# A change to a kernel

A Trainium2 kernel in raw Bass. Each change is traced through the code before it is run; then its result is given, and at the end why.

## The inputs

From the reference program:

~~~python
D_MODEL = 1024
BATCH = 1
SEQ = 512
DEPTH = 1
CHUNK = 64
N_MEM = 256
HEAD_DIM = 64
FOX_HEADS = 8
CHUNK_HEADS = 8
FOX_WIDTH = FOX_HEADS * HEAD_DIM
CHUNK_WIDTH = CHUNK_HEADS * HEAD_DIM
IN_COLS = 3 * FOX_WIDTH + FOX_HEADS + 3 * CHUNK_WIDTH
Q_BLOCK = 128
LEFT_CHUNKS = 8
REL_CLIP = 128
NUM_REL = CHUNK + REL_CLIP
MEM_HEADS = 4
MEM_HEAD_DIM = D_MODEL // MEM_HEADS
D_FF = -(-8 * D_MODEL // 768) * 256
EPS = 1e-6
NEG_INF = -1e30
N_MIXERS = 3
ATTN_GROUPS = ((128, 1), (512, 4), (2048, 16))
ATTN_N_GROUPS = len(ATTN_GROUPS)
ATTN_HEADS_PER_GROUP = 8
ATTN_HEAD_DIM = 64
ATTN_BLOCK = 128
ATTN_GROUP_WIDTH = ATTN_HEADS_PER_GROUP * ATTN_HEAD_DIM
ATTN_IN_WIDTH = ATTN_N_GROUPS * 3 * ATTN_GROUP_WIDTH
CONV_CHANNELS = D_MODEL
CONV_WIDTH = 31
HGRN_EXPAND = 128
HGRN_HEADS = D_MODEL // HGRN_EXPAND
HGRN_KEY_DIM = HGRN_HEADS * HGRN_EXPAND
HGRN_HEAD_V = D_MODEL // HGRN_HEADS
HGRN_VALUE_DIM = HGRN_HEADS * HGRN_HEAD_V
HGRN_CHUNK = 64
FFN_HIDDEN = 2816
def setup_inputs(seed=0):
    out = dict(first_inputs(seed))
    for name, value in second_inputs(seed + 1).items():
        if name != "x":
            out[name + "_2"] = value
    return out
def setup_inputs(seed=0):
    import zlib
    import numpy as np
    out = dict(_drawn_inputs(seed))
    spreads = {}
    factors = {'mixer_norm_2': 8.0,
     'ffn_norm_2': 6.859,
     'attn_q_gain_2': 8.0,
     'attn_k_gain_2': 8.0,
     'ffn_conv_b_2': 7.098}
    for name, (base, spread) in spreads.items():
        noise = np.random.default_rng([zlib.crc32(name.encode()), seed]).standard_normal(out[name].shape)
        drawn = base * np.exp(spread * noise) if base else spread * noise
        out[name] = __import__('jax').numpy.asarray(drawn.astype(out[name].dtype))
    for name, factor in factors.items():
        out[name] = (out[name] * factor).astype(out[name].dtype)
    return out
~~~

## The kernel

This version passes the check below. Parts that the changes do not touch are left out, as marked.

~~~python
import concourse.bass as bass
from concourse import mybir
from contextlib import ExitStack
S = 512
D = 1024
KT = D // 128
N_MEM = 256
HEADS = 8
HW = 512
N_REL = 192
D_FF = 2816
FT = D_FF // 128
IN_COLS = 3080
EPS = 1e-6
NEG = -1e30
CHUNK = 2048
CREDIT = 4
# ... lines 18 to 31 left out
        self.freed_by, self.chunk0, self.signal0, self.freed0 = freed_by, chunk0, signal0, freed0
        self.signal_end = signal0 + chunks * signals
        self.freed_end = freed0 + chunks * tiles
def plan():
    gemms, chunk, signal, freed = {}, 0, 0, {"act": 0, "dve": 0, "": 0}
    for name, n, signals, tiles, by in GEMMS:
        gemms[name] = Gemm(name, n, signals, tiles, by, chunk, signal, freed[by])
        chunk, signal, freed[by] = chunk + n, signal + n * signals, freed[by] + n * tiles
    return gemms, chunk
class Chunk:
    def __init__(self, gemm, i, per, o):
        at = gemm.chunk0 + o
        self.gemm, self.o, self.slot_o = gemm, o, o % 2
        self.c, self.g = i * per + o, i * per + at
        self.slot, self.next_slot = at % 2, (at + 1) % 2
        self.next_loads = i * (per // 2 * 32) + ((at + 1) // 2 * 32 + 32)
        self.before = i * (per * gemm.signals) + (gemm.signal0 + o * gemm.signals)
        self.freed = i * (per * gemm.tiles) + (gemm.freed0 + o * gemm.tiles)
        self.first = isinstance(i, int) and self.g == 0
        self.first_of_gemm = isinstance(i, int) and self.c == 0
        self.second_of_gemm = isinstance(i, int) and self.c == 1
        self.last_of_gemm = isinstance(i, int) and self.c == gemm.chunks - 1
        self.last = self.last_of_gemm and gemm.name == GEMMS[-1][0]
# ... lines 55 to 72 left out
        ch.gemm.name in ("mem_q", "ffn_up", "conv_up") and (ch.first_of_gemm or ch.second_of_gemm))
def two_blocks_kernel(nc, A, out):
    F, R = mybir.dt.float32, mybir.dt.float32r
    ALU, ACT, AX = mybir.AluOpType, mybir.ActivationFunctionType, mybir.AxisListType
    ds = bass.ds
    G, TOTAL = plan()
# ... lines 79 to 100 left out
    with ctx:
        def sb(name, shape, dt=F):
            return ctx.enter_context(nc.sbuf_tensor(name, shape, dt))
        def sem(name):
            return ctx.enter_context(nc.semaphore(name))
        raw = sb("raw", [128, 2, CHUNK])
        w_hi = sb("w_hi", [128, 2, CHUNK], R)
        w_lo = sb("w_lo", [128, 2, CHUNK], R)
        a_hi = sb("a_hi", [128, KT, S], R)
        a_lo = sb("a_lo", [128, KT, S], R)
        x_t = sb("x_t", [128, KT, S])
        arena = sb("arena", [128, 21504])
        work = sb("work", [128, 3072])
        masks = sb("masks", [128, 1152], R)
        ident = sb("ident", [128, 128])
        ident_r = sb("ident_r", [128, 128], R)
        sel_col = sb("sel_col", [128, HEADS])
        ones = sb("ones", [128, 128])
        mean_head = sb("mean_head", [128, 128])
# ... lines 120 to 125 stand in the diff
        gate_bias = sb("gate_bias", [8, 1])
        eps = sb("eps", [128, 1])
        x_sq = sb("x_sq", [128, 4])
        x_std = sb("x_std", [128, 4])
        x_rstd = sb("x_rstd", [128, 4])
        mem_sq = sb("mem_sq", [128, 4])
        mem_std = sb("mem_std", [128, 2])
        mem_rstd = sb("mem_rstd", [128, 2])
        row_sq = sb("row_sq", [128, 8])
        row_std = sb("row_std", [128, 8])
        row_rstd = sb("row_rstd", [128, 8])
        neg_max = sb("neg_max", [128, 4])
# ... lines 138 to 140 left out
        ps = ctx.enter_context(nc.psum_tensor("ps", [128, 8, 512], F))
# ... lines 142 to 150 left out
        def slots(start, n, width):
            return work[:, start:start + n * width].rearrange("p (a b) -> p a b", b=width)
# ... lines 153 to 170 left out
        y_1 = region(4096, KT, S)
# ... lines 172 to 175 left out
        y_ffn = region(12288, KT, S)
# ... lines 177 to 180 left out
        v_2 = region(12288, 12, HW)
# ... lines 182 to 186 left out
        sel_pad = masks[:, 640:896].rearrange("p (a n) -> p a n", a=2)
        decay_made = work[0:8, 0:S]
        band = masks[:, 0:896]
        stride_masks = masks[:, 896:1152]
        masks_made = region(14336, 1152)
        band_made, stride_made = masks_made[:, 0:896], masks_made[:, 896:1152]
# ... lines 193 to 200 stand in the diff
        weights_hi = sem("weights_hi")
        weights_split = sem("weights_split")
        tile_done = sem("tile_done")
        freed = {"act": sem("freed_by_act"), "dve": sem("freed_by_dve")}
        x_loaded = [sem(f"x_loaded_{b}") for b in range(4)]
        gain_loaded = sem("gain_loaded")
        x_squared, x_rooted, x_inverted, x_ready = (
            sem(n) for n in ("x_squared", "x_rooted", "x_inverted", "x_ready"))
        mem_loaded, vec_loaded, mem_step, mem_scaled = (
            sem(n) for n in ("mem_loaded", "vec_loaded", "mem_step", "mem_scaled"))
        rel_loaded, rel_stored, rel_spread = sem("rel_loaded"), sem("rel_stored"), sem("rel_spread")
        out_stored = sem("out_stored")
        const_step, const_ready, mask_step, mask_ready = (
            sem("const_step"), sem("const_ready"), sem("mask_step"), sem("mask_ready"))
        vec_cleared, vec_turned, vec_ready = sem("vec_cleared"), sem("vec_turned"), sem("vec_ready")
        gate_step, decay_ready = sem("gate_step"), sem("decay_ready")
        rel_row, rel_ready, rel_padded = sem("rel_row"), sem("rel_ready"), sem("rel_padded")
        bias_open = sem("bias_open")
        scores_done, max_done, probs_done, turned, turned_read, values_done, recip_done, heads_done = (
            sem(n) for n in ("scores_done", "max_done", "probs_done", "turned", "turned_read",
                             "values_done", "recip_done", "heads_done"))
        q_padded = sem("q_padded")
        packed_hi, packed_lo = sem("packed_hi"), sem("packed_lo")
        pad_cleared, pad_1_cleared, pad_2_cleared = sem("pad_cleared"), sem("pad_1_cleared"), sem("pad_2_cleared")
        row_step, heads_scaled = sem("row_step"), sem("heads_scaled")
        silu_done, gate_scaled, up_scaled = sem("silu_done"), sem("gate_scaled"), sem("up_scaled")
        rows_free = {n: sem(f"rows_free_{n}") for n in ("ffn_up", "conv_up")}
# ... lines 228 to 233 stand in the diff
        freed_down, down_done = sem("freed_down"), [sem("down_done_1"), sem("down_done_2")]
        out_turned, out_copied = sem("out_turned"), sem("out_copied")
        class Norm:
            def __init__(self, n, more):
                self.sq, self.added, self.sum, self.std, self.inverse, self.spread = (
                    sem(f"{n}_{s}") for s in ("sq", "added", "sum", "std", "inverse", "spread"))
# ... lines 240 to 247 stand in the diff
        turns = {n: Turn(n) for n in ("x", "xs", "mem", "mix", "memo", "dil")}
# ... lines 249 to 254 stand in the diff
            def __init__(self, base, pads0, pads, pairs, width):
                self.base, self.pads0, self.pads, self.pairs, self.width = base, pads0, pads, pairs, width
            def number(self, p, u):
                return p * 8 + (self.base + u)
            def last(self, p):
                return isinstance(p, int) and p == self.pairs - 1
# ... lines 261 to 294 left out
        class Heads64(Units):
# ... lines 296 to 313 left out
            def bias(self, u):
                return rel_pad[:, u // 4, (3 - u % 4) * 128:S]
            def value(self, p, u, b):
                return flat(p * 128 + (V_1 + (self.v + b) * HW + u // 4 * 64), 64)
            def out(self, p, u):
                return flat(p * 128 + (HEADS_1 + u % 4 * D + self.to + u // 4 * 64), 64)
        class MemoryHeads(Units):
            def keys(self, u):
                return N_MEM
            def pad(self, dve, p, half):
                dve.tensor_scalar(mem_q_pad[:, 2 * half:2 * half + 2, :],
                                  flat(p * (4 * S) + (MEM_Q + half * 2 * S), 2 * S).rearrange("p (a n) -> p a n", a=2),
                                  0.0625, None, ALU.mult).then_inc(q_padded, 1)
# ... lines 327 to 331 left out
                                     start=k == 0, stop=k == 1)
                return last
            def value(self, p, u, b):
                return flat(p * 512 + (MEM_V + b * D + u // 4 * 256), 256)
            def out(self, p, u):
# ... lines 337 to 342 stand in the diff
            def source(self, start):
                return arena[self.own, ds(start, S)]
            def hi(self, act, p, step):
                if step < 2:
                    act.activation(self.k_hi[self.own if step == 0 else self.other, :], self.source(p * S + 4 * S),
                                   ACT.Copy).then_inc(packed_hi, 1)
                else:
# ... lines 350 to 358 stand in the diff
            def score(self, pe, out, columns):
                pe.matmul(out, self.q[:, columns], self.k_hi, start=True, stop=False)
                return pe.matmul(out, self.q[:, columns], self.k_lo, start=False, stop=False)
        packed = [Packed(half) for half in range(2)]
        class DilatedHeads(Units):
# ... lines 364 to 366 left out
            def probs(self, u):
                return slots(0, 2, 768)[:, u % 2, :]
# ... lines 369 to 377 left out
            def pad(self, dve, p, half):
                rows = slice(64 * half, 64 * half + 64)
                for g in (1, 2):
                    dve.tensor_scalar(q_pad_2[rows, 2 * half + g - 1, :], arena[rows, ds(p * S + 8 * g * S, S)], 0.125, None,
                                      ALU.mult).then_inc(q_padded, 1)
            def score(self, pe, p, u):
# ... lines 384 to 386 left out
                for g in (1, 2):
                    at = S + (g - 1) * 128
# ... lines 389 to 392 left out
            def value(self, p, u, b):
                tile = b if b < 4 else 4 * (b - 3) + u % 4
                return flat(p * 128 + (V_2 + tile * HW + u // 4 * 64), 64)
# ... lines 396 to 409 left out
        def _(sp):
            def load_chunk(ch):
                sp.wait_ge(weights_split, ch.g + (CREDIT - 1))
                src = views[ch.gemm.name][ch.c]
                dst = raw[:, ch.slot, 0:HEADS * KT if ch.first else CHUNK]
                if len(src.shape) == 4:
                    dst = dst.rearrange("p (k h n) -> p k h n", k=KT, h=2)
                    halves = [(dst[:, :, h, :], src[:, :, h, :]) for h in range(2)]
                else:
                    k = src.shape[1]
                    dst = dst.rearrange("p (k n) -> p k n", k=k)
# ... lines 421 to 424 left out
            def load_vectors():
                def rows(name, v):
                    n, at = v.shape[0] // 128, VEC[name]
# ... lines 428 to 437 left out
                for name, key in (("q_gain", "attn_q_gain_2"), ("k_gain", "attn_k_gain_2")):
                    for half in range(2):
                        at = VEC[name]
# ... lines 441 to 545 left out
        def _(act):
            def split_hi(ch):
                act.wait_ge(raw_loaded[ch.next_slot], ch.next_loads)
                if not ch.first:
                    act.wait_ge(tile_done, ch.before)
                act.activation(w_hi[:, ch.next_slot, :], raw[:, ch.next_slot, :], ACT.Copy).then_inc(weights_hi, 1)
            def root_of(norm, src, scale=1.0 / D):
                act.wait_ge(norm.sum, 1)
                act.activation(tok_std[:, :], src, ACT.Sqrt, bias=eps[:, :], scale=scale).then_inc(norm.std, 1)
            def keep_rstd(norm):
                act.wait_ge(norm.spread, 1)
                act.activation(rstd[:, :], ps[:, 5, :], ACT.Copy).then_inc(norm.rstd, 1)
            def gained_hi(name, ready, tiles=range(KT)):
# ... lines 559 to 574 stand in the diff
            def turned_hi(turn, tiles, gain, columns):
                for f in range(tiles):
                    act.wait_ge(turn.turned, f + 1)
                    act.activation(columns(a_hi, f), ps[:, 4 + f % 4, :].rearrange("p (r j) -> p r j", r=4),
                                   ACT.Identity, scale=1.0 if gain is None else gain(f)).then_inc(turn.hi, 1)
            def gained_tiles(name):
                return lambda ch, j, src: act.activation(flat(ch.c * (2 * S) + (Y_1 + j * S), S), src, ACT.Identity,
                                                         scale=vcol(name, ch.c * 2 + j))
            def tiles_out(name, write, norm=None, split_ahead=False):
                def body(ch):
                    if not (split_ahead and ch.first_of_gemm):
                        split_hi(ch)
                    for j in range(2):
                        act.wait_ge(tile_done, ch.before + (j + 1))
                        if norm is not None:
                            tile = 2 * ch.c + j
                            act.wait_ge(norm.added, tile + (CREDIT - 3))
                            act.activation(squares[:, 2 * ch.o + j, :], ps[:, 2 * ch.o + j, :], ACT.Square)\
                               .then_inc(norm.sq, 1)
                        write(ch, j, ps[:, (ch.o * 2 + j) % 4, :]).then_inc(freed["act"], 1)
# ... lines 595 to 602 left out
            def exps(units, p, u):
                n = units.number(p, u)
                act.wait_ge(max_done, n + 1)
                if units is CHUNKED:
                    act.wait_ge(recip_done, n - 3)
                    act.activation(units.probs(u), units.probs(u), ACT.Exp, scale=-1.0,
                                   bias=neg_max[:, u % 4:u % 4 + 1],
# ... lines 610 to 648 left out
            first = Chunk(G["forget"], 0, 2, 0)
# ... lines 650 to 678 left out
            for f in range(KT):
                act.wait_ge(turns["mem"].turned, f + 1)
                act.activation(a_hi[:, f, 0:N_MEM], ps[:, 4 + f % 4, 0:N_MEM], ACT.Identity,
                               scale=vcol("mem_kv_pre", f)).then_inc(turns["mem"].hi, 1)
# ... lines 683 to 719 left out
            def rows_hi(ch):
                if not ch.last:
                    split_hi(ch)
                if not ch.last_of_gemm:
                    to = 2 * ((ch.o + 1) % 2)
                    act.activation(a_hi[:, to:to + 2, :], pair_of_hidden(ch.c + 1), ACT.Copy).then_inc(hidden_hi, 1)
            def first_rows_hi(gemm, written):
                act.wait_ge(hidden_written, written + 2)
                act.wait_ge(rows_free[gemm], 1)
                act.activation(a_hi[:, 0:2, :], hidden[:, 0:2, :], ACT.Copy).then_inc(hidden_hi, 1)
            act.wait_ge(mask_ready, 8)
            act.activation(masks[:, :], masks_made, ACT.Copy).then_inc(mask_ready, 1)
# ... lines 732 to 735 left out
            for k in range(KT):
                norm = norms["ffn_post"]
                act.wait_ge(down_done[0], k + 1)
                if k >= 4:
                    act.wait_ge(norm.added, CREDIT + k - 3)
                act.activation(squares[:, k % 4, :], ps[:, k, :], ACT.Square).then_inc(norm.sq, 1)
# ... lines 742 to 755 stand in the diff
                    act.wait_ge(tile_done, ch.before + (t % 2 + 1))
                    act.wait_ge(dil_mean, n - 1 + CREDIT)
# ... lines 758 to 773 stand in the diff
                    square(2 * c), root(2 * c - 1), square(2 * c + 1), root(2 * c)
# ... lines 775 to 781 stand in the diff
            def wide(ch):
                split_hi(ch)
                if ch.c == 1:
                    gained_hi("ffn_2", x_block2, range(4))
            over_chunks(act, G["dil_out"], wide, peel=1)
            split_hi(Chunk(G["conv_up"], 0, 2, 0))
            gained_hi("ffn_2", x_block2, range(4, KT))
            rstd_out("ffn_2", "conv_up")
            def conv_gate(ch):
# ... lines 791 to 793 left out
                for j in range(2):
                    act.wait_ge(up_scaled, 2 * ch.c + (j + 1 + FT))
                    act.wait_ge(hidden_written, ch.c + (2 * CREDIT + FT - 1))
                    act.activation(conv[:, 2 * ch.slot_o + j, :], up[:, 2 * ch.slot_o + j, :], ACT.Identity,
                                   bias=vcol("conv_b", ch.c + j * FT), scale=vcol("tap2", ch.c + j * FT))\
# ... lines 799 to 804 left out
            for f in range(KT):
                act.wait_ge(out_turned, f + 1)
                act.activation(out_tok[:, f, :], ps[:, f, :], ACT.Copy).then_inc(out_copied, 1)
        @block.vector
        def _(dve):
            def split_lo(ch):
# ... lines 811 to 815 left out
                dve.tensor_tensor(w_lo[:, ch.next_slot, :], raw[:, ch.next_slot, :],
                                  w_hi[:, ch.next_slot, :].bitcast(F), ALU.subtract).then_inc(weights_split, 1)
            def invert(norm):
                dve.wait_ge(norm.std, 1)
                dve.reciprocal(tok_rstd[:, :], tok_std[:, :]).then_inc(norm.inverse, 1)
                dve.wait_ge(norm.inverse, 1)
                dve.tensor_tensor(diagonal.rearrange("p (b n) -> p b n", b=4),
# ... lines 823 to 853 stand in the diff
                invert(norm)
                dve.wait_ge(norm.spread, 1)
                for k in range(KT + 2):
                    if k < KT:
                        dve.tensor_tensor(y[:, k, :], y[:, k, :], ps[:, 5, :], ALU.mult).then_inc(norm.value, 1)
                    if k == 0:
                        dve.wait_ge(norm.value, 1)
                        dve.tensor_tensor(x_t[:, 0, :], x_t[:, 0, :], y[:, 0, :], ALU.add).then_inc(x_added[name], 1)
                    if after and k >= 2:
                        gained_lo(after, k - 2)
            def turned_lo(turn, tiles, gain, columns):
                for f in range(tiles):
                    dve.wait_ge(turn.hi, f + 1)
                    src = ps[:, 4 + f % 4, :].rearrange("p (r j) -> p r j", r=4)
                    hi = columns(a_hi, f).bitcast(F)
                    if gain is None:
                        dve.tensor_tensor(columns(a_lo, f), src, hi, ALU.subtract).then_inc(turn.read, 1)
                    else:
                        dve.scalar_tensor_tensor(out=columns(a_lo, f), in0=src, scalar=gain(f), in1=hi,
                                                 op0=ALU.mult, op1=ALU.subtract).then_inc(turn.read, 1)
            def splits(name, split_ahead=False):
                over_chunks(dve, G[name], lambda ch: None if split_ahead and ch.first_of_gemm else split_lo(ch),
# ... lines 876 to 891 stand in the diff
                        dve.wait_ge(turned, n + 1 - units.deep)
                        if u % 4 == 0:
                            dve.wait_ge(rel_padded, p * 2 + (u // 4 + 1))
                        dve.sem_inc(bias_open, 1)
                        dve.tensor_tensor_reduce(out=units.probs(u), in0=units.scores(u),
                                                 in1=units.bias(u), scale=-1.0, scalar=3e38, op0=ALU.add,
# ... lines 898 to 914 left out
            def heads_out(units):
                def f(p, u):
                    n = units.number(p, u)
                    dve.wait_ge(probs_done, n + 1)
                    dve.reciprocal(row_recip[:, u % 4:u % 4 + 1], row_sum[:, u % 4:u % 4 + 1]).then_inc(recip_done, 1)
                    dve.wait_ge(recip_done, n + 1)
                    dve.wait_ge(values_done, n + 1)
                    dve.tensor_scalar(units.out(p, u), ps[:, 2 + u % 2, 0:units.width], row_recip[:, u % 4:u % 4 + 1],
                                      None, ALU.mult).then_inc(heads_done, 1)
                return f
            def attention(units):
# ... lines 926 to 932 stand in the diff
            dve.memset(mean_head[:, :], 0.0).then_inc(pad_cleared, 1)
            dve.wait_ge(pad_cleared, 1)
            dve.memset(mean_head[0:64, 0:64], 1.0 / 64).then_inc(pad_cleared, 1)
            dve.memset(mean_head[64:128, 64:128], 1.0 / 64).then_inc(pad_cleared, 1)
            dve.sem_inc(weights_split, CREDIT)
            dve.sem_inc(freed["dve"], CREDIT)
            dve.sem_inc(hidden_written, CREDIT)
            dve.sem_inc(dil_rstd, CREDIT)
            for s in (max_done, turned_read, recip_done, heads_done):
                dve.sem_inc(s, CREDIT)
            for b in range(4):
                dve.wait_ge(x_loaded[b], 16)
                dve.tensor_tensor_reduce(out=work[:, (b % 2) * D:(b % 2 + 1) * D], in0=x_tok[:, b, :], in1=x_tok[:, b, :],
                                         scale=1.0, scalar=0.0, op0=ALU.mult, op1=ALU.add,
                                         accum_out=x_sq[:, b:b + 1]).then_inc(x_squared, 1)
                dve.wait_ge(x_rooted, b + 1)
                dve.reciprocal(x_rstd[:, b:b + 1], x_std[:, b:b + 1]).then_inc(x_inverted, 1)
            dve.wait_ge(weights_hi, 1)
            dve.tensor_tensor(w_lo[:, 0, 0:HEADS * KT], raw[:, 0, 0:HEADS * KT], w_hi[:, 0, 0:HEADS * KT].bitcast(F),
                              ALU.subtract).then_inc(weights_split, 1)
# ... lines 953 to 987 left out
            for n in range(4):
                dve.tensor_tensor_reduce(out=slots(0, 4, S)[:, n, :], in0=mem_tok[:, n, :], in1=mem_tok[:, n, :],
                                         scale=1.0, scalar=0.0, op0=ALU.mult, op1=ALU.add,
# ... lines 991 to 1016 left out
            for b in range(4):
                for half in range(2):
                    n = 2 * b + half
                    part = heads_1[:, b, half * HW:(half + 1) * HW]
# ... lines 1021 to 1030 left out
            for b in range(4):
                part = stride_made[:, 128:256].rearrange("p (a b) -> p b a", b=4)[:, b, :]
# ... lines 1033 to 1050 left out
            def scaled(ch, j, signal):
                dve.wait_ge(tile_done, ch.before + (j + 1))
                dve.tensor_tensor(up[:, 2 * ch.slot_o + j, :], ps[:, 2 * ch.slot_o + j, :], rstd[:, :],
                                  ALU.mult).then_inc(signal, 1)
            def gated(ch):
                if ch.first_of_gemm:
                    dve.wait_ge(norms["ffn_pre"].rstd, 1)
# ... lines 1058 to 1065 left out
                dve.sem_inc(freed["dve"], 2)
                dve.wait_ge(silu_done, ch.c + 1)
                dve.tensor_tensor(arena[:, ds(ch.c * S, S)], gate_act[:, ch.slot_o, :],
                                  up[:, 2 * ch.slot_o + 1, :], ALU.mult).then_inc(hidden_written, 1)
            def rows_lo(ch, base):
                if not ch.last:
                    split_lo(ch)
                if not ch.last_of_gemm:
                    to = 2 * ((ch.o + 1) % 2)
                    dve.wait_ge(hidden_hi, ch.c + (base + 2))
                    dve.tensor_tensor(a_lo[:, to:to + 2, :], pair_of_hidden(ch.c + 1),
                                      a_hi[:, to:to + 2, :].bitcast(F), ALU.subtract).then_inc(hidden_split, 1)
            def first_rows_lo(base):
                dve.wait_ge(hidden_hi, base + 1)
                dve.tensor_tensor(a_lo[:, 0:2, :], hidden[:, 0:2, :], a_hi[:, 0:2, :].bitcast(F),
# ... lines 1081 to 1095 stand in the diff
                        dve.wait_ge(dil_rstd, n + 1 + CREDIT)
                        dve.scalar_tensor_tensor(
                            out=arena[:, ds(n * S, S)], in0=ps[:, t % 4, :],
                            scalar=vcol("q_gain" if c < 2 else "k_gain", grp), in1=rstd[:, :],
                            op0=ALU.mult, op1=ALU.mult).then_inc(freed["dve"], 1)
# ... lines 1101 to 1109 stand in the diff
            attention(DILATED)
            turned_lo(turns["dil"], 4, None, lambda a, f: a[:, 4 + f, :].rearrange("p (j r) -> p r j", r=4))
            def wide(ch):
                split_lo(ch)
                if ch.c == 1:
                    for k in range(4):
                        gained_lo("ffn_2", k)
                for j in range(4):
                    dve.wait_ge(tile_done, ch.before + (j + 1))
                    xt = x_t[:, 4 * ch.c + j, :]
                    dve.tensor_tensor(xt, xt, ps[:, j, :], ALU.add).then_inc(x_block2, 1)
                dve.wait_ge(x_block2, 4 * ch.c + 4)
                dve.sem_inc(freed["dve"], 4)
# ... lines 1123 to 1126 left out
            def convolved(ch):
                if ch.first_of_gemm:
                    dve.wait_ge(norms["ffn_2"].rstd, 1)
# ... lines 1130 to 1137 left out
                for j in range(2):
                    u, src = conv[:, 2 * ch.slot_o + j, :], up[:, 2 * ch.slot_o + j, :]
# ... lines 1140 to 1159 left out
        def _(pe):
# ... lines 1161 to 1172 left out
            def feature_chunk(ch, bank0, tokens=S, tiles=2, k_tiles=KT):
                first = KT - k_tiles
# ... lines 1175 to 1205 left out
            def opening(ch, ready, after=None, tiles=2, k_tiles=KT):
                chunk_ready(ch)
                whi, wlo = weights(ch.slot, k_tiles)
                for k in range(k_tiles):
                    pe.wait_ge(ready, k + 1)
                    for j in range(tiles):
                        cols = slice(j * 128, j * 128 + 128)
                        at = KT - k_tiles + k
# ... lines 1214 to 1247 left out
            def down(name, previous, base, after=None):
                def body(ch):
# ... lines 1250 to 1252 left out
                    done = down_done[int(base > 0)]
                    for j in (4, 5, 6, 7, 0, 1, 2, 3) if ch.first_of_gemm else range(8):
                        if ch.first_of_gemm and j == 0:
                            enter(name, previous)
                        for k in range(2):
                            cols = slice(j * 128, j * 128 + 128)
                            at = 2 * (ch.o % 2) + k
                            last = three(ps[:, j, :], (whi[:, k, cols], wlo[:, k, cols]),
                                         (a_hi[:, at, :], a_lo[:, at, :]), ch.first_of_gemm and k == 0,
                                         k == 1, across=True)
                        if ch.last_of_gemm:
                            last.then_inc(done, 1)
                            if after:
                                after(j)
                    if ch.last_of_gemm:
                        pe.wait_ge(done, 8)
                        pe.sem_inc(tile_done, 1)
# ... lines 1270 to 1278 stand in the diff
                pe.wait_ge(norm.added, CREDIT + KT - 1)
                by_token(square_sum, True, False)
# ... lines 1281 to 1292 stand in the diff
                last.then_inc(norm.spread, 1)
            def turn(t, tiles, src, blocks=4):
                for f in range(tiles):
                    if f >= 4:
                        pe.wait_ge(t.read, f - 3)
                    for b in range(blocks):
                        last = pe.transpose(ps[:, 4 + f % 4, b * 128:(b + 1) * 128], src(f, b), ident[:, :])
# ... lines 1300 to 1343 left out
            def turning(t, src, tiles=KT):
                for f in range(4):
                    turn_tile(t, f, src)
                def after(k):
                    if k + 4 < tiles:
                        turn_tile(t, k + 4, src)
                return after
            after = turning(turns["xs"], lambda f, b: x_scaled[:, b, f * 128:(f + 1) * 128])
            first = Chunk(G["forget"], 0, 2, 0)
# ... lines 1353 to 1386 left out
            after = turning(turns["mix"], lambda f, b: heads_1[:, b, f * 128:(f + 1) * 128])
            feature_major("mix_out", "mem_v", ready=turns["mix"].read, after=after)
            summed(norms["mix_post"])
            feature_major("mem_q", "mix_out", ready=norms["mem_pre"].ready)
            enter("", "mem_q")
            attention(MEMORY)
            pe.wait_ge(heads_done, CREDIT + 80)
            after = turning(turns["memo"], lambda f, b: heads_1[:, b, f * 128:(f + 1) * 128])
            feature_major("mem_o", "mem_q", ready=turns["memo"].read, after=after)
            summed(norms["mem_post"])
            feature_major("ffn_up", "mem_o", ready=norms["ffn_pre"].ready, tail=1)
# ... lines 1398 to 1409 stand in the diff
                ch = Chunk(G["dil_in"], grp, 6, c)
                if c >= 4:
                    token_chunk(ch, "dve", 2 * c, 2, lambda: head_mean(8 * grp + 7, 7) if c == 4 else None)
                    return
                if ch.first_of_gemm:
                    opening(ch, norms["mixer_2"].ready)
                    return
                chunk_ready(ch)
                whi, wlo = weights(ch.slot, KT)
                for j in range(2):
                    t = 2 * c + j
                    pe.wait_ge(freed["dve"], ch.freed + (j + 1))
                    cols = slice(j * 128, j * 128 + 128)
# ... lines 1423 to 1431 stand in the diff
            enter("", "dil_in")
            pe.wait_ge(mask_ready, 9)
            attention(DILATED)
            pe.wait_ge(heads_done, CREDIT + 112)
            turning(turns["dil"], lambda f, b: heads_2[:, f, b * 128:(b + 1) * 128], 4)
            feature_major("dil_out", "dil_in", tiles=4, k_tiles=4, ready=turns["dil"].read)
            feature_major("conv_up", "dil_out", ready=norms["ffn_2"].ready, tail=1)
            def out_tile(f):
                pe.wait_ge(x_final, f + 1)
                for b in range(4):
                    last = pe.transpose(ps[:, f, b * 128:(b + 1) * 128], x_t[:, f, b * 128:(b + 1) * 128], ident[:, :])
# ... lines 1443 to 1465 left out
~~~

## The check

Each version is built for the chip and then run in the instruction-level simulator with its race detector on. The run must end, and the outputs must be finite and agree with the reference within bounds. A version can fail by a data race, a semaphore race, a deadlock, NaN or inf, wrong values, a read of memory that it has not written, or a refusal by the build. The simulator fills memory that was never written with NaN and refuses most reads of bytes that still belong to an earlier tile.

## Change 1, to the kernel above

~~~diff
--- before.py
+++ after.py
@@ -120,6 +120,7 @@
         std = sb("std", [128, S])
         tok_std = sb("tok_std", [128, 4])
         tok_rstd = sb("tok_rstd", [128, 4])
+        tok_eps_mean = sb("tok_eps_mean", [128, 4])
         rstd = sb("rstd", [128, S])
         mix_gain = sb("mix_gain", [128, KT])
         vec = sb("vec", [128, 3 * 128])
@@ -193,8 +194,8 @@
         squares = slots(0, 4, S)
         square_sum = slots(4 * S, 1, S)[:, 0, :]
         diagonal = slots(5 * S, 1, S)[:, 0, :]
-        normed = slots(4 * S, 2, S)
-        x_squares = {"mem_pre": y_1, "ffn_pre": y_1, "ffn_2": y_ffn}
+        eps_mean = square_sum
+        x_squares = {"mem_pre": y_1, "ffn_pre": y_1, "mixer_2": y_ffn, "ffn_2": y_ffn}
         vec_rows = region(20480, 3, 128)
         x_flat = x_t[:, :, :].rearrange("p k n -> p (k n)")
         raw_loaded = [sem("raw_loaded_0"), sem("raw_loaded_1")]
@@ -228,6 +229,7 @@
         x_added = {n: sem(f"x_added_{n}") for n in ("mix_post", "mem_post", "ffn_post")}
         hidden_written, hidden_hi, hidden_split = sem("hidden_written"), sem("hidden_hi"), sem("hidden_split")
         conv_base, conv_tap = sem("conv_base"), sem("conv_tap")
+        dil_added = sem("dil_added")
         dil_sq, dil_mean, dil_std, dil_rstd, dil_written = (
             sem(n) for n in ("dil_sq", "dil_mean", "dil_std", "dil_rstd", "dil_written"))
         x_block2, x_final = sem("x_block2"), sem("x_final")
@@ -240,8 +242,7 @@
                 self.value, self.rstd, self.hi, self.ready = (
                     sem(f"{n}_{s}") if s in more else None for s in ("value", "rstd", "hi", "ready"))
         norms = {n: Norm(n, ("value",)) for n in ("mix_post", "mem_post", "ffn_post")}
-        norms.update({n: Norm(n, ("rstd", "hi", "ready")) for n in ("mem_pre", "ffn_pre", "ffn_2")})
-        norms["mixer_2"] = Norm("mixer_2", ("value", "rstd", "hi", "ready"))
+        norms.update({n: Norm(n, ("rstd", "hi", "ready")) for n in ("mem_pre", "ffn_pre", "mixer_2", "ffn_2")})
         class Turn:
             def __init__(self, n):
                 self.turned, self.hi, self.read = sem(f"{n}_turned"), sem(f"{n}_hi"), sem(f"{n}_read")
@@ -249,6 +250,11 @@
         VEC = {"mix_pre": 0, "mix_post": 8, "mem_pre": 16, "mem_kv_pre": 24, "mem_post": 32, "ffn_pre": 40,
                "ffn_post": 48, "mixer_2": 56, "ffn_2": 64, "fox_out": 72, "chunk_out": 76, "conv_b": 80,
                "tap0": 128, "tap1": 172, "tap2": 256, "q_gain": 300, "k_gain": 303}
+        def operand_tile(a, name, k):
+            tile = a[:, k, :]
+            return tile.rearrange("p (r j) -> p j r", r=4) if name == "mixer_2" else tile
+        def in_order_of(name, tile):
+            return tile.rearrange("p (j r) -> p j r", r=4) if name == "mixer_2" else tile
         def vcol(name, k):
             return vec[:, ds(k + VEC[name], 1)]
         class Units:
@@ -337,6 +343,7 @@
                 return flat(p * 512 + (HEADS_1 + u % 4 * D + u // 4 * 256), 256)
         class Packed:
             def __init__(self, half):
+                self.half = half
                 self.own = slice(64 * half, 64 * half + 64)
                 self.other = slice(64 - 64 * half, 128 - 64 * half)
                 self.q, self.k_hi, self.k_lo = (a_hi[:, 3 * half + n, :] for n in range(3))
@@ -350,9 +357,12 @@
                     act.activation(self.q[self.own, :], self.source(p * S), ACT.Copy, scale=0.125)\
                        .then_inc(packed_hi, 1)
             def lo(self, dve, p):
+                done = p * 6 + 3 * self.half
+                dve.wait_ge(packed_hi, done + 1)
                 for rows in (self.own, self.other):
                     dve.tensor_tensor(self.k_lo[rows, :], self.source(p * S + 4 * S), self.k_hi[self.own, :].bitcast(F),
                                       ALU.subtract).then_inc(packed_lo, 1)
+                dve.wait_ge(packed_hi, done + 3)
                 dve.scalar_tensor_tensor(out=self.q[self.other, :], in0=self.source(p * S), scalar=0.125,
                                          in1=self.q[self.own, :].bitcast(F), op0=ALU.mult, op1=ALU.subtract)\
                    .then_inc(packed_lo, 1)
@@ -559,16 +569,13 @@
                 norm = norms[name]
                 for k in tiles:
                     act.wait_ge(ready, k + 1)
-                    act.activation(a_hi[:, k, :], x_t[:, k, :], ACT.Identity, scale=vcol(name, k)).then_inc(norm.hi, 1)
+                    act.activation(operand_tile(a_hi, name, k), in_order_of(name, x_t[:, k, :]), ACT.Identity,
+                                   scale=vcol(name, k)).then_inc(norm.hi, 1)
                     act.activation(x_squares[name][:, k, :], x_t[:, k, :], ACT.Square).then_inc(norm.sq, 1)
             def rstd_out(name, gemm):
                 split_hi(Chunk(G[gemm], 0, 2, 1))
                 root_of(norms[name], ps[:, 4, 0:4])
                 keep_rstd(norms[name])
-            def squared(norm, k):
-                if k >= 4:
-                    act.wait_ge(norm.added, k - 3)
-                act.activation(squares[:, k % 4, :], x_t[:, k, :], ACT.Square).then_inc(norm.sq, 1)
             def later_split_hi(ch):
                 if not (ch.first_of_gemm or ch.second_of_gemm):
                     split_hi(ch)
@@ -742,14 +749,12 @@
                 act.activation(y_ffn[:, k, :], ps[:, k, :], ACT.Identity, scale=vcol("ffn_post", k)).then_inc(freed_down, 1)
             split_hi(Chunk(G["dil_in"], 0, 6, 0))
             root_of(norms["ffn_post"], ps[:, 4, 0:4])
-            for k in range(KT):
-                act.wait_ge(x_added["ffn_post"], k + 1)
-                squared(norms["mixer_2"], k)
-            root_of(norms["mixer_2"], ps[:, 4, 0:4])
-            keep_rstd(norms["mixer_2"])
-            for k in range(KT):
-                act.wait_ge(norms["mixer_2"].value, k + 1)
-                act.activation(a_hi[:, k, :], normed[:, k % 2, :], ACT.Copy).then_inc(norms["mixer_2"].hi, 1)
+            gained_hi("mixer_2", x_added["ffn_post"])
+            split_hi(Chunk(G["dil_in"], 0, 6, 1))
+            def mixer_norm_out():
+                root_of(norms["mixer_2"], ps[:, 4, 0:4])
+                act.wait_ge(norms["mixer_2"].spread, 1)
+                act.activation(eps_mean, ps[:, 5, :], ACT.Copy).then_inc(norms["mixer_2"].rstd, 1)
             def dil_tiles(grp, c):
                 def square(t):
                     n = 8 * grp + t
@@ -758,16 +763,16 @@
                     act.activation(squares[:, t % 2, :], ps[:, t % 4, :], ACT.Square).then_inc(dil_sq, 1)
                 def root(t):
                     n = 8 * grp + t
-                    act.wait_ge(dil_mean, n + 1 + CREDIT)
-                    act.wait_ge(dil_rstd, n + CREDIT)
-                    act.activation(std[:, :], ps[:, 4 + t % 2, :], ACT.Sqrt, bias=eps[:, :]).then_inc(dil_std, 1)
+                    act.wait_ge(dil_added, n + 1)
+                    act.activation(std[:, :], std[:, :], ACT.Sqrt).then_inc(dil_std, 1)
                 ch = Chunk(G["dil_in"], grp, 6, c)
-                if not ch.first_of_gemm:
+                if not (ch.first_of_gemm or ch.second_of_gemm):
                     split_hi(ch)
                 if ch.first_of_gemm:
                     square(0), square(1)
+                    mixer_norm_out()
                 elif ch.second_of_gemm:
-                    root(0), square(2), root(1), square(3), root(2)
+                    square(2), root(0), square(3), root(1), root(2)
                 elif c == 0:
                     square(0), square(1), root(0)
                 elif c < 4:
@@ -775,7 +780,8 @@
                 elif c == 4:
                     root(7)
             dil_groups(act, dil_tiles)
-            act.wait_ge(freed["dve"], CREDIT + G["dil_in"].freed_end)
+            act.wait_ge(freed["dve"], CREDIT + G["dil_in"].freed0 + 8)
+            act.wait_ge(tile_done, G["dil_in"].signal_end)
             attention(DILATED)
             strided = lambda a, f: a[:, 4 + f, :].rearrange("p (j r) -> p r j", r=4)
             turned_hi(turns["dil"], 4, None, strided)
@@ -823,31 +829,28 @@
                                   ident[:, :].rearrange("p (b n) -> p b n", b=1).to_broadcast([128, 4, 128]),
                                   tok_rstd[:, :].rearrange("p (b n) -> p b n", n=1).to_broadcast([128, 4, 128]),
                                   ALU.mult).then_inc(norm.inverse, 1)
-            def operand(name, src):
-                norm = norms[name]
-                def value(k):
-                    if k >= 2:
-                        dve.wait_ge(norm.ready, k - 1)
-                    dst = normed[:, k % 2, :].rearrange("p (r j) -> p j r", r=4)
-                    a, b = (v.rearrange("p (j r) -> p j r", r=4) for v in (src[:, k, :], rstd[:, :]))
-                    dve.scalar_tensor_tensor(out=dst, in0=a, scalar=vcol(name, k), in1=b,
-                                             op0=ALU.mult, op1=ALU.mult).then_inc(norm.value, 1)
-                value(0)
-                for k in range(KT):
-                    if k + 1 < KT:
-                        value(k + 1)
-                    dve.wait_ge(norm.hi, k + 1)
-                    dve.tensor_tensor(a_lo[:, k, :], normed[:, k % 2, :], a_hi[:, k, :].bitcast(F),
-                                      ALU.subtract).then_inc(norm.ready, 1)
             def invert_pre(name):
                 dve.wait_ge(norms[name].sq, KT)
                 dve.tensor_reduce(square_sum, x_squares[name].rearrange("p k n -> p n k"), axis=AX.X, op=ALU.add)\
                    .then_inc(norms[name].added, 1)
-                invert(norms[name])
+                if name != "mixer_2":
+                    invert(norms[name])
+            def invert_mixer(norm):
+                dve.wait_ge(norm.sum, 1)
+                dve.tensor_scalar(tok_eps_mean[:, :], ps[:, 4, 0:4], EPS / D, EPS * EPS, ALU.mult, ALU.add)\
+                   .then_inc(norm.inverse, 1)
+                dve.wait_ge(norm.inverse, 1)
+                dve.tensor_tensor(diagonal.rearrange("p (b n) -> p b n", b=4),
+                                  ident[:, :].rearrange("p (b n) -> p b n", b=1).to_broadcast([128, 4, 128]),
+                                  tok_eps_mean[:, :].rearrange("p (b n) -> p b n", n=1).to_broadcast([128, 4, 128]),
+                                  ALU.mult).then_inc(norm.inverse, 1)
+                dve.wait_ge(norm.std, 1)
+                dve.reciprocal(tok_rstd[:, :], tok_std[:, :]).then_inc(norm.inverse, 1)
             def gained_lo(name, k):
                 dve.wait_ge(norms[name].hi, k + 1)
-                dve.scalar_tensor_tensor(out=a_lo[:, k, :], in0=x_t[:, k, :], scalar=vcol(name, k),
-                                         in1=a_hi[:, k, :].bitcast(F), op0=ALU.mult, op1=ALU.subtract)\
+                dve.scalar_tensor_tensor(out=operand_tile(a_lo, name, k), in0=in_order_of(name, x_t[:, k, :]),
+                                         scalar=vcol(name, k), in1=operand_tile(a_hi, name, k).bitcast(F),
+                                         op0=ALU.mult, op1=ALU.subtract)\
                    .then_inc(norms[name].ready, 1)
             def residual(name, y, after=None):
                 norm = norms[name]
@@ -876,16 +879,13 @@
                             peel=int(split_ahead))
             def pad(units, p, half):
                 units.pad(dve, p, half)
-            def pack_lo(p, half):
-                dve.wait_ge(packed_hi, p * 6 + (3 * half + 3))
-                packed[half].lo(dve, p)
             def lead(units):
                 def f(p, u):
                     n = units.number(p, u)
                     if units is DILATED and u == 4 and not units.last(p):
-                        pack_lo(p + 1, 0)
+                        packed[0].lo(dve, p + 1)
                     if units is DILATED and u == 0 and not isinstance(p, int):
-                        pack_lo(p, 1)
+                        packed[1].lo(dve, p)
                     dve.wait_ge(scores_done, n + 1)
                     dve.wait_ge(probs_done, n - 3)
                     if units is CHUNKED:
@@ -926,7 +926,7 @@
                 for half in range(2):
                     pad(units, 0, half)
                     if units is DILATED:
-                        pack_lo(0, half)
+                        packed[half].lo(dve, 0)
                 units.pipeline(dve, lead=lead(units), turn=turned_out(units), values=heads_out(units))
             dve.memset(vec_rows, 0.0).then_inc(vec_cleared, 1)
             dve.memset(eps[:, :], EPS).then_inc(const_ready, 1)
@@ -1081,15 +1081,18 @@
                                   ALU.subtract).then_inc(hidden_split, 1)
             over_chunks(dve, G["ffn_up"], gated, peel=1, tail=1)
             over_chunks(dve, G["ffn_down"], lambda ch: rows_lo(ch, 0))
-            residual("ffn_post", y_ffn)
-            invert(norms["mixer_2"])
+            residual("ffn_post", y_ffn, "mixer_2")
+            invert_pre("mixer_2")
+            invert_mixer(norms["mixer_2"])
             dve.wait_ge(norms["mixer_2"].rstd, 1)
-            operand("mixer_2", x_t)
             def dil_tiles(grp, c):
                 ch = Chunk(G["dil_in"], grp, 6, c)
                 for j in range(2):
                     if c < 4:
                         t, n = 2 * c + j, 8 * grp + (2 * c + j)
+                        dve.wait_ge(dil_mean, n + 1 + CREDIT)
+                        dve.wait_ge(dil_rstd, n + CREDIT)
+                        dve.tensor_tensor(std[:, :], ps[:, 4 + t % 2, :], eps_mean, ALU.add).then_inc(dil_added, 1)
                         dve.wait_ge(dil_std, n + 1)
                         dve.wait_ge(freed["dve"], ch.freed + (j + CREDIT))
                         dve.reciprocal(rstd[:, :], std[:, :]).then_inc(dil_rstd, 1)
@@ -1101,9 +1104,11 @@
                     else:
                         t = 2 * c + j
                         dve.wait_ge(tile_done, ch.before + (j + 1))
-                        dve.tensor_copy(v_2[:, ds(4 * grp + 2 * j, 2), (c - 4) * 256:(c - 3) * 256],
-                                        ps[:, t % 4, :].rearrange("p (b n) -> p b n", b=2))\
-                           .then_inc(freed["dve"], 1)
+                        for b in range(2):
+                            last = dve.tensor_scalar(v_2[:, 4 * grp + (2 * j + b), (c - 4) * 256:(c - 3) * 256],
+                                                     ps[:, t % 4, b * 256:(b + 1) * 256],
+                                                     tok_rstd[:, 2 * j + b:2 * j + b + 1], None, ALU.mult)
+                        last.then_inc(freed["dve"], 1)
             dil_groups(dve, dil_tiles)
             dve.wait_ge(freed["dve"], CREDIT + G["dil_in"].freed_end)
             dve.wait_ge(pad_2_cleared, 1)
@@ -1270,9 +1275,10 @@
                     else:
                         last.then_inc(tile_done, 1)
                 over_chunks(pe, G[name], body)
-            def by_token(of, first, last):
+            def by_token(of, first, last, by_residue=False):
                 for b in range(4):
-                    at = pe.matmul(ps[:, 4, b:b + 1], of[:, b * 128:(b + 1) * 128], ones[:, 0:1],
+                    part = of.rearrange("p (j r) -> p r j", r=4)[:, b, :] if by_residue else of[:, b * 128:(b + 1) * 128]
+                    at = pe.matmul(ps[:, 4, b:b + 1], part, ones[:, 0:1],
                                    start=first and b == 0, stop=last, skip_group_check=True)
                 return at
             def summed(norm):
@@ -1281,12 +1287,6 @@
                 pe.wait_ge(norm.sq, KT)
                 by_token(squares[:, 3, :], False, True).then_inc(norm.sum, 1)
                 spread(norm)
-            def sums(norm):
-                def after(k):
-                    pe.wait_ge(norm.sq, k + 1)
-                    at = by_token(squares[:, k % 4, :], k == 0, k == KT - 1)
-                    at.then_inc(norm.added if k < KT - 1 else norm.sum, 1)
-                return after
             def spread(norm):
                 pe.wait_ge(norm.inverse, 2)
                 last = pe.matmul(ps[:, 5, :], ones[:, :], diagonal, start=True, stop=True)
@@ -1398,12 +1398,10 @@
             down("ffn_down", "ffn_up", 0)
             pe.wait_ge(freed_down, KT)
             summed(norms["ffn_post"])
-            after = sums(norms["mixer_2"])
-            for k in range(KT):
-                after(k)
-            spread(norms["mixer_2"])
             def head_mean(n, t):
                 pe.wait_ge(dil_sq, n + 1)
+                if not (isinstance(n, int) and n < 2):
+                    pe.wait_ge(dil_added, n - 1)
                 pe.matmul(ps[:, 4 + t % 2, :], mean_head[:, :], squares[:, t % 2, :], start=True, stop=True)\
                   .then_inc(dil_mean, 1)
             def dil_tiles(grp, c):
@@ -1423,9 +1421,17 @@
                     for k in range(KT):
                         last = three(ps[:, t % 4, :], (whi[:, k, cols], wlo[:, k, cols]),
                                      (a_hi[:, k, :], a_lo[:, k, :]), k == 0, k == KT - 1)
+                        if ch.second_of_gemm and j == 0 and k == 5:
+                            pe.wait_ge(norms["mixer_2"].added, 1)
+                            by_token(square_sum, True, True, by_residue=True).then_inc(norms["mixer_2"].sum, 1)
                     last.then_inc(tile_done, 1)
                     if ch.second_of_gemm and j == 0:
+                        spread(norms["mixer_2"])
                         head_mean(0, 0)
+                        continue
+                    if ch.second_of_gemm:
+                        pe.wait_ge(norms["mixer_2"].rstd, 1)
+                        head_mean(1, 1)
                     if t >= 1:
                         head_mean(8 * grp + (t - 1), t - 1)
             dil_groups(pe, dil_tiles)
~~~

### Trace

1. Hunks in order.
 - `tok_eps_mean`: [128,4] F, 16 B per partition.
 - `normed` goes; `eps_mean = square_sum` (work 4S..5S); `x_squares["mixer_2"] = y_ffn`.
 - New semaphore `dil_added`; `norms["mixer_2"]` loses `value`.
 - New helpers `operand_tile` and `in_order_of`.
 - `Packed.lo` now holds its own waits, on 6p+3·half+1 and then +3.
 - `gained_hi` writes through `operand_tile`; `squared` goes.
 - ScalarE: `gained_hi("mixer_2", ...)`, an early `split_hi` for chunk 1, `mixer_norm_out`, and `root` in place on `std`.
 - The wait before DILATED becomes `freed0 + 8` plus `tile_done`.
 - VectorE: `operand` goes, `invert_mixer` comes, `gained_lo` is permuted, `eps_mean` is added per tile, v is scaled by `tok_rstd`.
 - TensorE: `by_residue`, the sum inside chunk 1, `spread` after tile 2, `head_mean` waiting on `dil_added`. Banks 4 and 5.

2. Is the algebra right? With q' unnormalised and r² = 1/(ms+eps), q·rsqrt(mean q²+eps) = q'/sqrt(mean q'² + eps·(ms+eps)). `tensor_scalar(..., EPS / D, EPS * EPS, mult, add)` on the sum gives eps·ms + eps². `root` drops its bias and takes `std` with `eps_mean` already added. The values agree.

3. Is the token order right? `operand_tile` puts token 4j+r at column r·128+j. `by_residue` puts the sum of token 4p+b at ps[p,4,b], and diagonal block b carries it to column b·128+p. v tile 2j+b uses `tok_rstd` column 2j+b, the same residue order. Closed.

4. `y_ffn[:, k, :]` is overwritten by a ScalarE square after `x_added["ffn_post"] >= k+1`, so after tile k was added. The printed `residual` shows an addition only for k == 0, yet the baseline already waits `x_added["ffn_post"], k + 1` up to 8; that piece is unchanged. `gained_lo` for tile k-2 waits `hi` k-1, which ScalarE gives after the addition; no cycle is seen.

5. Chunk flow. `split_hi` of chunk 0 fills slot 1 for chunk 1; the early `split_hi` of chunk 1 waits for the two signals of chunk 0 and refills slot 0. `dil_tiles` now skips it for `second_of_gemm`, so the count stays the same. Chunk 1 tile 2 waits freed0+3 and tile 3 freed0+4. CREDIT 4 meets both without VectorE, so TensorE reaches the sum before any tile is freed.

6. Does the first pair deadlock? ScalarE: square(0), square(1) need `dil_mean` 3 and 4, met by the credit that `n - 1 + CREDIT` implies. It then waits `sum`, which TensorE gives after k == 5 of tile 2, once `added` is 1. VectorE answers with two `inverse` increments, TensorE spreads, ScalarE copies bank 5 to `eps_mean`, and `rstd` is 1. Then `head_mean(1, 1)` goes on. square(2) needs `dil_mean` 5, from `head_mean(0, 0)`; root(0) needs `dil_added` 1, from VectorE after `rstd`. head_mean for n=2 needs `dil_sq` 3 and `dil_added` 1. No cycle.

7. `eps_mean` shares bytes with `square_sum`. The write follows `spread`, which TensorE issues after `by_token` has read `square_sum`, and ScalarE has also seen `sum`. VectorE reads only after `rstd`. Ordered.

8. Bank 4 from the sum on. Writer: `by_token(square_sum, ...)` into ps[:,4,0:4], then `sum` = 1. Reader one, ScalarE: `root_of(norms["mixer_2"], ps[:, 4, 0:4])`, waits `sum` and increments `std`. Reader two, VectorE: `dve.wait_ge(norm.sum, 1)` then `tensor_scalar(tok_eps_mean, ps[:, 4, 0:4], ...)`, `inverse` = 1. Are these two ordered? Both wait for the same `sum`; VectorE waits for `std` only before the reciprocal, two instructions later. ScalarE does its squares earlier and may well be parked on `sum` too. The Trainium skill's PSUM page counts ScalarE-read with VectorE-read in one bank × quadrant as a collision.

9. Next writer of bank 4, after `spread(norms["mixer_2"])`: `head_mean(0, 0)`, which writes all of ps[:, 4, :] since t = 0. What has TensorE waited for?
 - `spread` waits `inverse` 2. The increments are the `tensor_scalar` (1), the diagonal (2), and the reciprocal (3). Only the third follows `norm.std`.
 - `head_mean(0, 0)` waits `dil_sq` 1, from square(0), which ScalarE issues before `mixer_norm_out`.
 - The `dil_added` wait is skipped: `n < 2`.
 - `norms["mixer_2"].rstd`, which would come after ScalarE's root, is waited for only before `head_mean(1, 1)`.
 So no printed wait orders ScalarE's Sqrt read of ps[:,4,0:4] before TensorE's overwrite. In `invert`, the second `inverse` came after `norm.std`, so `spread` used to carry that order; `invert_mixer` moved the `std` wait behind it. The reader and writer share bank and bytes.

10. Could another wait close it? Between the sum and `head_mean(0, 0)` TensorE runs the rest of k = 5..7 of tile 2 and the spread, whose only waits are those above. Chunk 1's weight wait came before the sum. Nothing closes it.

11. Other places. `head_mean` n ≥ 2 overwrites bank 4+t%2 after `dil_added` n-1, the read of tile n-2: ordered. `std` is rewritten after `dil_rstd` n+CREDIT, the preceding reciprocal: ordered. `Packed.lo` waits +1 before reading `k_hi[own]` and +3 before `q[own]`: the `hi` steps give these in that order. v's two `tensor_scalar` reads have one increment on the second, and VectorE is a strict FIFO. Operands are legal: one PSUM input each.

12. Forecast: arithmetic and waits run through, but bank 4 has an unordered ScalarE read against TensorE's `head_mean(0, 0)` write, on every schedule, and the unordered pair of reads in step 8 is a bank conflict besides. The first is certain as a missing edge, so a data race is the expected report.

Verdict before the run: it fails with a data race (chance of passing: 9 in 100).

### Result

The version failed with a data race.

~~~text
PsumBankConflict: PSUM bank conflict (core 0): Activation READ(ps) and the earlier DVE READ(ps) both use PSUM bank 4, partitions 0-31, and nothing orders them: the earlier instruction is DVE instruction #683 and engine Activation is only synchronized with DVE instructions through #682.
Prior Instruction I-4032 : DVE TensorScalarPtr wait:S[mixer_2_sum]>=1 out=[dt.float32@tok_eps_mean_set:[[4, 128], [1, 4]]] in=[dt.float32@ps_set+2048:[[4096, 128], [1, 4]], 0.0000000009765625, 0.000000000001] op0=AluOpType.mult reverse0=False op1=AluOpType.add reverse1=False apply_transpose=False is_tensor_scalar_addr=False is_scalar_tensor_tensor=False is_tensor_tensor_scan=False negate_second_output=False  update:S[mixer_2_inverse]++1
Current Instruction I-2030 : ACT Activation wait:S[mixer_2_sum]>=1 out=[dt.float32@tok_std_set:[[4, 128], [1, 4]]] in=[dt.float32@ps_set+2048:[[4096, 128], [1, 4]], dt.float32@eps_set:[[1, 128], [1, 1]], 0.0009765625, 0] func=ActivationFunctionType.Sqrt  update:S[mixer_2_std]++1
~~~

## Trying a fix

Steps 8 and 9 found this fault. DVE #683 is the `TensorScalarPtr` that writes `tok_eps_mean`; the Activation is the Sqrt of `root_of`. Both wait only for `mixer_2_sum`. Taking `norm.std` before the VectorE read orders both reads and makes the second `inverse`, hence `spread` and `head_mean(0, 0)`, follow the Sqrt.

~~~diff
--- before.py
+++ after.py
@@ -837,5 +837,5 @@
                     invert(norms[name])
             def invert_mixer(norm):
-                dve.wait_ge(norm.sum, 1)
+                dve.wait_ge(norm.std, 1)
                 dve.tensor_scalar(tok_eps_mean[:, :], ps[:, 4, 0:4], EPS / D, EPS * EPS, ALU.mult, ALU.add)\
                    .then_inc(norm.inverse, 1)
@@ -845,5 +845,4 @@
                                   tok_eps_mean[:, :].rearrange("p (b n) -> p b n", n=1).to_broadcast([128, 4, 128]),
                                   ALU.mult).then_inc(norm.inverse, 1)
-                dve.wait_ge(norm.std, 1)
                 dve.reciprocal(tok_rstd[:, :], tok_std[:, :]).then_inc(norm.inverse, 1)
             def gained_lo(name, k):
~~~

The chain becomes `sum`, ScalarE read, `std`, VectorE read, `inverse` 2, spread, mean. ScalarE reaches its Sqrt after square(0) and square(1), which need only chunk 0 and the initial credit, so no new cycle appears. No count or space changes. `tok_rstd` is still written before the first `rstd` of the tiles. The remaining risk is a later fault that the first report hid, in the tile pipeline, the scaled v or the early start of DILATED, where some lines are left out. Chance of passing: 82 in 100.

The patched version passed the check.

The run confirms the moved wait under the simulator; the patched version was not run on a chip. The patch cures the fault: both reads of bank 4 are ordered, and the write of `head_mean(0, 0)` follows both. It gives up the overlap of `tok_eps_mean` and the diagonal with the Sqrt; the reciprocal still comes after the diagonal. The forecast's "initial credit" for `dil_mean` rests on a left-out line. No other printed place shows the slip.

## Why change 1 failed

The rule is that two engines may not touch one PSUM bank and quadrant unordered, reads included. Before the change `invert` waited `norm.std` and read `tok_std` in SBUF, so VectorE never read bank 4 for this norm. On a chip, overlapping reads would do harm: the Trainium skill's PSUM page measured ScalarE-read with VectorE-read raising `PSUM_COLLISION`, with readers mostly getting wrong data.

The trace in hindsight. The forecast of a data race was right. Step 8 found the reported pair and cited the rule that decides it. Step 12 ranked it second, "a bank conflict besides", behind the unordered `head_mean(0, 0)` write of step 9. Step 9's missing edge follows from the printed waits; it was not reported, and it is closed in the patched version, where both `inverse` increments that `spread` awaits follow `std`.

Step 6 rests on the same left-out credit of `dil_mean`. Steps 8 and 9 decide the case, and both hold.

To carry over. When a change gives a second engine its own read of a PSUM bank, check that, where the two share a quadrant, one engine's access waits for the other's to complete, in either order: two reads released by one semaphore count as a conflict if nothing else orders them. When a wait moves behind an increment, also check who relied on that increment.
